# A change to a kernel

A Trainium2 kernel in Tile. Each change is traced through the code before it is run; then its result is given, and at the end why.

## The inputs

From the reference program:

~~~python
D_MODEL = 2048
BATCH = 1
SEQ = 512
DEPTH = 1
CHUNK = 64
N_META = 16
HEAD_DIM = 128
D_ATTN = D_MODEL // 2
ATTN_HEADS = D_ATTN // HEAD_DIM
POOL_WINDOWS = (2, 4, 8, 16)
N_POOL_GROUPS = len(POOL_WINDOWS)
D_POOL = D_MODEL // 2
POOL_GROUP_DIM = D_POOL // N_POOL_GROUPS
D_FF = 11 * D_MODEL // 4
CONV_WIDTH = 3
Q_BLOCK = 128
EPS = 1e-6
SPLIT_SIZES = (D_ATTN, D_ATTN, D_ATTN, ATTN_HEADS, D_POOL, D_MODEL, D_MODEL)
SPLIT_IDX = tuple(int(i) for i in np.cumsum(SPLIT_SIZES)[:-1])
D_IN = sum(SPLIT_SIZES)
F_OFF = 3 * D_ATTN
kernel_name = 'hybrid_fox_pool_convffn'
_drawn_inputs = setup_inputs
def setup_inputs(seed: int = 0) -> dict:
    key = jax.random.key(seed)
    ks = jax.random.split(key, 18)
    f32 = jnp.float32
    nrm = lambda k, shape, s: jax.random.normal(k, shape, f32) * s
    gain = lambda k, n: jnp.ones((DEPTH, n), f32) + nrm(k, (DEPTH, n), 0.02)
    b_in = nrm(ks[4], (DEPTH, D_IN), 0.02)
    f_bias = jax.random.uniform(ks[5], (DEPTH, ATTN_HEADS), f32, 1.0, 5.0)
    b_in = b_in.at[:, F_OFF:F_OFF + ATTN_HEADS].add(f_bias)
    return {
        'x': nrm(ks[0], (BATCH, SEQ, D_MODEL), 1.0),
        'meta_tokens': nrm(ks[1], (N_META, D_MODEL), 1.0),
        'mix_pre_g': gain(ks[2], D_MODEL),
        'w_in': nrm(ks[3], (DEPTH, D_MODEL, D_IN), D_MODEL ** -0.5),
        'b_in': b_in,
        'w_attn_o': nrm(ks[6], (DEPTH, D_ATTN, D_MODEL), D_ATTN ** -0.5),
        'pool_w': nrm(ks[7], (DEPTH, N_POOL_GROUPS, POOL_GROUP_DIM, POOL_GROUP_DIM), POOL_GROUP_DIM ** -0.5),
        'pool_scale': jnp.ones((DEPTH, D_POOL), f32) + nrm(ks[8], (DEPTH, D_POOL), 0.1),
        'w_pool_o': nrm(ks[9], (DEPTH, D_POOL, D_MODEL), D_POOL ** -0.5),
        'w_out': nrm(ks[10], (DEPTH, D_MODEL, D_MODEL), D_MODEL ** -0.5),
        'mix_post_g': gain(ks[11], D_MODEL),
        'ffn_pre_g': gain(ks[12], D_MODEL),
        'w_ffn_up': nrm(ks[13], (DEPTH, D_MODEL, 2 * D_FF), D_MODEL ** -0.5),
        'ffn_conv_w': nrm(ks[14], (DEPTH, CONV_WIDTH, 2 * D_FF), CONV_WIDTH ** -0.5),
        'ffn_conv_b': nrm(ks[15], (DEPTH, 2 * D_FF), 0.02),
        'w_ffn_down': nrm(ks[16], (DEPTH, D_FF, D_MODEL), D_FF ** -0.5),
        'ffn_post_g': gain(ks[17], D_MODEL),
    }
def setup_inputs(seed=0):
    import zlib
    import numpy as np
    out = dict(_drawn_inputs(seed))
    spreads = {}
    factors = {'mix_pre_g': 2.981,
     'mix_post_g': 3.519,
     'ffn_pre_g': 3.493,
     'ffn_conv_b': 3.475,
     'ffn_post_g': 4.884}
    for name, (base, spread) in spreads.items():
        noise = np.random.default_rng([zlib.crc32(name.encode()), seed]).standard_normal(out[name].shape)
        drawn = base * np.exp(spread * noise) if base else spread * noise
        out[name] = __import__('jax').numpy.asarray(drawn.astype(out[name].dtype))
    for name, factor in factors.items():
        out[name] = (out[name] * factor).astype(out[name].dtype)
    return out
~~~

## The kernel

This version passes the check below.

~~~python
from contextlib import ExitStack
import concourse.bass as bass
import concourse.tile as tile
from concourse import mybir
from concourse._compat import with_exitstack
F32 = mybir.dt.float32
F32R = mybir.dt.float32r
AF = mybir.ActivationFunctionType
OP = mybir.AluOpType
AX = mybir.AxisListType
PSUM = bass.MemoryType.PSUM
DRAM = bass.MemoryType.DRAM
RAW, HI, LO = 6, 4, 4
LOOK = 3
NOUT = 6
P = 128
D = 2048
KT = D // P
META = 16
SEQ = 512
L = META + SEQ
T0 = META - 2
NT = L - T0
NA = 258
NB = 256
HB = T0 + NA
H2 = L - NA
XN = L // 2
HK = KT // 2
H = 8
DFF = 5632
FT = DFF // P
GRP = 4
NG = FT // GRP
EPS = 1e-6
NF = 64
NEG = -1e30
SCALE = P ** -0.5
C_BIN = 0
C_G = [64, 80, 96, 112]
C_W = 128
C_B = C_W + 3 * 88
C_PS = C_B + 88
C_BF = C_PS + 8
C_N = C_BF + 1
def f32(ap):
    return ap.bitcast(F32)
@with_exitstack
def block(ctx, tc, xT, win, wf, wao, wpw, wpo, wout, wup, wdn, consts, out):
    nc = tc.nc
    ctx.enter_context(tc.manual_schedule())
    act, dve, pool, pe = nc.scalar, nc.vector, nc.gpsimd, nc.tensor
    cp = ctx.enter_context(tc.tile_pool(name="const", bufs=1))
    fp = ctx.enter_context(tc.tile_pool(name="act", bufs=NF))
    wp = ctx.enter_context(tc.tile_pool(name="wts", bufs=2))
    sp = ctx.enter_context(tc.tile_pool(name="small", bufs=4))
    psum = ctx.enter_context(ExitStack())
    dp = ctx.enter_context(tc.tile_pool(name="dram", bufs=1, space=DRAM))
    def F(name, dt=F32, n=L):
        return fp.tile([P, n], dt, name=name, tag="F")
    banks = []
    def psum_banks(name, single):
        psum.close()
        banks[:] = psum.enter_context(tc.tile_pool(name=name, bufs=8, space=PSUM)), single
    def mm_ps(name):
        return banks[0].tile([P, 1024], F32, name=name, tag="mm", bufs=3)
    def s_ps(name):
        return banks[0].tile([P, 512], F32, name=name, tag="s", bufs=banks[1])
    psum_banks("psum", 8)
    cs = cp.tile([P, C_N], F32, name="cs")
    def col(i, n=1):
        return cs[:, i:i + n]
    order = []
    NC = 4
    qkv = [t for h in range(H) for t in (h, 8 + h, 16 + h)]
    xpairs = list(zip(qkv[NC::2], qkv[NC + 1::2]))
    gates = [(32 + i, 33 + i) for i in range(0, 32, 2)]
    for i in range(4):
        xpairs += [(24 + 2 * i, 25 + 2 * i)] + gates[4 * i:4 * i + 4]
    order += [("in", m) for m in qkv[:NC]]
    order += [("pair", ("in", a), ("in", b)) for a, b in xpairs]
    order += [("pw",)] + [("po", j) for j in range(8)] + [("ao", j) for j in range(8)]
    out_steps = [(i, (0, 1)) for i in range(2, NOUT)] + [(i, (0,)) for i in (0, 1)]
    out_steps += [(i, (0,)) for i in range(NOUT, KT)] + [(i, (1,)) for i in (0, 1, *range(NOUT, KT))]
    order += [("out", i) for i, _ in out_steps]
    NH = 6
    KE, KX = 5, 5
    ups = lambda f0, f1: [("up", s * FT + f) for f in range(f0, f1) for s in (0, 1)]
    order += ups(0, NH) * 2
    order += [("pair", ("up", f), ("up", FT + f)) for f in range(NH, FT)]
    order += [("dn", g, m) for g in range(NG) for m in range(4)]
    srcs = {
        "in": lambda m: win[m], "ao": lambda c: wao[c], "pw": lambda: wpw, "po": lambda c: wpo[c],
        "out": lambda m: wout[m], "up": lambda m: wup[m], "dn": lambda g, m: wdn[g, m],
    }
    loads, units, base = [], [], []
    for key in order:
        base.append(len(units))
        if key[0] == "pair":
            at0 = len(loads)
            for src in key[1:]:
                loads += [(srcs[src[0]](src[1]), c) for c in (0, 1024)]
            units += [(i, at0) for i in ("11", "12", "S2", "S1", "S3", "S4", "22")]
        else:
            for c in (0, 1024):
                units.append(("", len(loads)))
                loads.append((srcs[key[0]](*key[1:]), c))
    raws, sources, ready, sums = {}, {}, {}, {}
    at = {"load": 0, "sum": 0, "hi": 0, "lo": 0, "use": 0, "live": 0}
    NU = len(units)
    NL = len(loads)
    def load_next():
        n = at["load"]
        if n < NL:
            src, c = loads[n]
            raw = wp.tile([P, 1024], F32, name="wraw", tag="wraw", bufs=RAW)
            nc.sync.dma_start(raw, src[:, c:c + 1024])
            raws[n] = raw
            at["load"] += 1
            at["live"] += 1
    def raw_of(n):
        while at["load"] <= n:
            load_next()
        return raws.get(n)
    def drop(n):
        del raws[n]
        at["live"] -= 1
    def load_ahead():
        while at["load"] < NL and at["live"] < RAW:
            load_next()
    def make_source():
        i = at["sum"]
        kind, n = units[i]
        if kind == "":
            sources[i] = raw_of(n)
        else:
            a11, a12, a21, a22 = (raw_of(n + j) for j in range(4))
            if kind == "S2":
                for name in ("S1", "S2"):
                    sums[name] = wp.tile([P, 1024], F32, name="wsum", tag="wsum", bufs=2)
                dve.tensor_tensor(sums["S1"], a21, a22, op=OP.add)
                dve.tensor_tensor(sums["S2"], sums["S1"], a11, op=OP.subtract)
            elif kind == "S3":
                dve.tensor_tensor(a21, a11, a21, op=OP.subtract)
                drop(n)
            elif kind == "S4":
                dve.tensor_tensor(a12, a12, sums["S2"], op=OP.subtract)
            sources[i] = {"11": a11, "12": a12, "S3": a21, "S4": a12, "22": a22}.get(kind) or sums[kind]
        at["sum"] += 1
    def make_hi():
        i = at["hi"]
        while at["sum"] <= i:
            make_source()
        ready[i] = [wp.tile([P, 1024], F32R, name="whi", tag="whi", bufs=HI)]
        act.copy(ready[i][0], sources[i])
        at["hi"] += 1
    def make_lo():
        i = at["lo"]
        while at["hi"] <= i:
            make_hi()
        lo = wp.tile([P, 1024], F32R, name="wlo", tag="wlo", bufs=LO)
        dve.tensor_tensor(lo, sources.pop(i), f32(ready[i][0]), op=OP.subtract)
        ready[i].append(lo)
        kind, n = units[i]
        last = {"": 0, "S3": 2, "S4": 1, "22": 3}.get(kind)
        if last is not None:
            drop(n + last)
        at["lo"] += 1
    def prepare(n, ahead=1, ahead2=None):
        n = min(n, NU - 8)
        while at["lo"] < n:
            make_lo()
            for step, d, make in (("sum", 2 * ahead if ahead2 is None else ahead2, make_source), ("hi", ahead, make_hi)):
                if at[step] < min(at["lo"] + d, NU - 8):
                    make()
    def weights(*key, ahead=1):
        n = at["use"]
        assert order[n] == key, (order[n], key)
        at["use"] += 1
        u = base[n]
        prepare(u + (LOOK if ahead else 1), ahead)
        if ahead:
            load_ahead()
        def w(t):
            if t >= 8 and ahead:
                prepare(u + 1 + LOOK)
                load_ahead()
            c = P * (t % 8)
            hi, lo = ready[u + t // 8]
            return hi[:, c:c + P], lo[:, c:c + P]
        return w
    def pair_weights(*key):
        n = at["use"]
        assert order[n] == ("pair", *key), (order[n], key)
        at["use"] += 1
        u = base[n]
        def unit(i):
            prepare(u + i + 1 + LOOK, 0, 1)
            load_ahead()
            hi, lo = ready[u + i]
            return lambda k: (hi[:, P * k:P * (k + 1)], lo[:, P * k:P * (k + 1)])
        return unit
    def last_weights(i):
        at["quarter"] = at.get("quarter", 2 * NL - 16)
        while at["quarter"] < min(2 * NL, 2 * NL - 16 + i + 5):
            q = at["quarter"]
            raw = raw_of(q // 2)[:, 512 * (q % 2):512 * (q % 2 + 1)]
            hi, lo = F("dh", F32R, 512), F("dl", F32R, 512)
            split(raw, hi, lo)
            last_w.append((hi, lo))
            at["quarter"] += 1
            if q % 2:
                drop(q // 2)
            load_ahead()
        return last_w[i]
    last_w = []
    class Side:
        def __init__(self):
            self.gens, self.wait = [], 0.0
        def add(self, gen):
            self.gens.append(gen)
        def tick(self, us):
            if self.gens:
                self.wait -= us
            while self.gens and self.wait <= 0:
                try:
                    self.wait += next(self.gens[0])
                except StopIteration:
                    self.gens.pop(0)
        def finish(self):
            while self.gens:
                self.wait = 0.0
                self.tick(0.0)
    side, side2 = Side(), Side()
    def split(src, hi, lo):
        act.copy(hi, src)
        dve.tensor_tensor(lo, src, f32(hi), op=OP.subtract)
    def mm3(parts, nk, w, x, more=False):
        us = sum(3 * (xs.stop - xs.start) / 2330.0 for _, xs in parts)
        for k in range(nk):
            wh, wl = w(k)
            xh, xl = x(k)
            for j, (a, b) in enumerate(((wh, xh), (wh, xl), (wl, xh))):
                for po, xs in parts:
                    pe.matmul(po, a, b[:, xs], start=k == 0 and j == 0 and not more,
                              stop=k == nk - 1 and j == 2, skip_group_check=more)
            side.tick(us)
            side2.tick(us)
    ones = cp.tile([P, P], F32, name="ones")
    pool.memset(ones, 1.0)
    ident = cp.tile([P, P], F32, name="ident")
    pool.affine_select(ident, ones, [[1, P]], OP.is_equal, 0.0, base=0, channel_multiplier=-1)
    def rstd_from(accs, dst, n):
        a, s = F("rs_a", n=n), F("rs_s", n=n)
        m = n // 2 if n > 512 else n
        for c in (slice(i, i + m) for i in range(0, n, m)):
            ps = s_ps("ps_rs")[:, :m]
            for j, t in enumerate(accs):
                pe.matmul(ps, ones, t[:, c], start=j == 0, stop=j == len(accs) - 1)
            dve.tensor_scalar(a[:, c], ps, 1.0 / D, EPS, op0=OP.mult, op1=OP.add)
        act.activation(s, a, AF.Sqrt)
        dve.reciprocal(dst, s)
        dve.tensor_tensor(s, a, dst, op=OP.mult)
        dve.scalar_tensor_tensor(s, s, -0.5, dst, op0=OP.mult, op1=OP.mult)
        dve.scalar_tensor_tensor(dst, s, 1.5, dst, op0=OP.add, op1=OP.mult)
    FULL = [(slice(248, 512), slice(0, 264)), (slice(512, 776), slice(264, 528))]
    TAIL = [(slice(254, 512), slice(T0, HB)), (slice(512, 768), slice(HB, L))]
    wfr = cp.tile([P, KT * H + KT], F32, name="wfr")
    xr = [F("xr") for _ in range(KT)]
    nc.sync.dma_start(wfr, wf)
    for k in range(KT):
        nc.sync.dma_start(xr[k], xT[k])
        if k in (1, 7, 13, 15):
            load_next()
        if k == 2:
            nc.sync.dma_start(cs, consts)
    warm = sp.tile([P, 1], F32, name="warm", bufs=1)
    dve.memset(warm, 0.0)
    act.activation(warm, warm, AF.Identity)
    wf_s2 = [wp.tile([P, 8, P], F32R, name="wf_s", tag="wlo", bufs=LO) for _ in range(2)]
    wfr3 = wfr[:, :KT * H].rearrange("p (k m) -> p k m", m=H)
    dve.memset(f32(wf_s2[0]), 0.0)
    pool.memset(f32(wf_s2[1]), 0.0)
    def split_f(t):
        src = wfr3[:, 8 * t:8 * t + 8]
        act.copy(wf_s2[t][:, :, 0:H], src)
        dve.tensor_tensor(wf_s2[t][:, :, 32:32 + H], src, f32(wf_s2[t][:, :, 0:H]), op=OP.subtract)
    xb = {}
    def split_x(k, g):
        for parts in (((0, 0, XN), (1, XN, L)) if k < HK else ((2, 0, L),)):
            e, c0, c1 = parts
            if e < 2:
                t = F("xb", F32R)
                hi, lo = t[:, :XN], t[:, XN:]
                xb[e, k] = hi, lo
            else:
                hi, lo = F("xh", F32R), F("xl", F32R)
                for n in range(2):
                    c = slice(XN * n, XN * (n + 1))
                    xb[n, k] = hi[:, c], lo[:, c]
            act.activation(hi, xr[k][:, c0:c1], AF.Identity, scale=g)
            dve.scalar_tensor_tensor(lo, xr[k][:, c0:c1], g, f32(hi), op0=OP.mult, op1=OP.subtract)
    def x_step(pss, w, k):
        for j, (a, b) in enumerate(((0, 0), (0, 1), (1, 0))):
            for e in range(2):
                pe.matmul(pss[e], w[a], xb[e, k][b], start=k == 0 and j == 0, stop=k == KT - 1 and j == 2)
    xacc = [F("acc"), F("acc")]
    sq = {}
    def square_sum(k):
        if k >= 2:
            (pool if k % 2 else dve).tensor_tensor(xacc[k % 2], xacc[k % 2], sq.pop(k), op=OP.add)
    pf, pq = ([s_ps(n)[:, :XN] for _ in range(2)] for n in ("pf", "pq"))
    w_f = lambda k: wf_s2[k // 8][:, k % 8]
    w_q = None
    for k in range(KT):
        g = wfr[:, KT * H + k:KT * H + k + 1]
        if k == 0:
            split_f(0)
        split_x(k, g)
        if k == 1:
            w_q = weights("in", 0, ahead=0)
            split_f(1)
        if k < 2:
            act.activation(xacc[k], xr[k], AF.Square)
        else:
            sq[k] = F("sq")
            if k % 2:
                pool.tensor_tensor(sq[k], xr[k], xr[k], op=OP.mult)
            else:
                act.activation(sq[k], xr[k], AF.Square)
        if k >= 3:
            square_sum(k - 3)
        for j in range(2):
            for e in range(2):
                pe.matmul(pf[e], w_f(k), xb[e, k][j], start=k == 0 and j == 0, stop=k == KT - 1 and j == 1)
        for kk in ((), (0, 1))[k == 1] if k < 2 else (k,):
            x_step(pq, w_q(kk), kk)
        if k == 7:
            make_lo()
    for k in range(KT - 3, KT):
        square_sum(k)
    rstd = cp.tile([P, L], F32, name="rstd")
    c_dram = dp.tile([H, L], F32, name="c_dram")
    ccol = cp.tile([P, 4, H], F32, name="ccol")
    ccol2 = cp.tile([2, H], F32, name="ccol2")
    cmeta = cp.tile([2, H, META], F32, name="cmeta")
    def norm_x():
        dve.tensor_tensor(xacc[0], xacc[0], xacc[1], op=OP.add)
        yield 8.0
        rstd_from(xacc[:1], rstd, L)
    def forget():
        fx, fa = (wp.tile([P, 1024], F32, name=n, tag="wsum", bufs=2)[:H, :L] for n in ("fx", "fa"))
        fb, fc = (F(n)[:H] for n in ("fb", "fc"))
        for e in range(2):
            c = slice(XN * e, XN * (e + 1))
            act.copy(fa[:, c], pf[e][32:32 + H])
            dve.tensor_tensor(fx[:, c], fa[:, c], pf[e][:H], op=OP.add)
        dve.tensor_tensor(fx, fx, rstd[:H], op=OP.mult)
        act.activation(fx, fx, AF.Identity, bias=cs[:H, C_BF:C_BF + 1])
        act.activation(fa, fx, AF.Abs)
        yield 1.0
        act.activation(fa, fa, AF.Exp, scale=-1.0)
        dve.tensor_scalar(fb, fa, 1.0, None, op0=OP.add)
        act.activation(fc, fb, AF.Ln)
        yield 1.0
        dve.tensor_scalar(fb, fb, -1.0, None, op0=OP.add)
        dve.tensor_tensor(fa, fa, fb, op=OP.subtract)
        dve.tensor_tensor(fc, fc, fa, op=OP.add)
        dve.scalar_tensor_tensor(fx, fx, 0.0, fc, op0=OP.min, op1=OP.subtract)
        yield 1.0
        cur, nxt = fx, fa
        sh = 1
        while sh < L:
            dve.tensor_copy(nxt[:, :sh], cur[:, :sh])
            dve.tensor_tensor(nxt[:, sh:], cur[:, sh:], cur[:, :L - sh], op=OP.add)
            cur, nxt = nxt, (fb if nxt is fa else fa)
            sh *= 2
            yield 1.0
        nc.gpsimd.dma_start(c_dram, cur)
        nc.gpsimd.dma_start(cmeta, c_dram[:, :META].unsqueeze(0).to_broadcast([2, H, META]))
        yield 1.0
    def forget_columns():
        cur = F("fc")[:H]
        nc.gpsimd.dma_start(cur, c_dram)
        pc = s_ps("pc")
        for i in range(4):
            pe.transpose(pc[:, 8 * i:8 * i + 8], cur[:, META + P * i:META + P * (i + 1)], ident[:H, :H])
        dve.tensor_copy(ccol, pc[:, :32].rearrange("p (i h) -> p i h", h=H))
        pc2 = s_ps("pc2")
        pe.transpose(pc2[:2, :H], cur[:, T0:META], ident[:H, :H])
        dve.tensor_copy(ccol2, pc2[:2, :H])
    def strassen(keys, blocks, n, skip=0, late=None):
        unit = pair_weights(*keys)
        a, b, c = (s_ps(x)[:, :n] for x in ("pua", "pub", "puc"))
        zg, zv = F("z"), F("z")
        def product(i, ps, block, more=False):
            mm3([(ps, slice(0, n))], HK, unit(i), blocks[block], more)
        gl, gr, vl, vr = zg[:, :n], zg[:, n:2 * n - skip], zv[:, :n], zv[:, n:2 * n - skip]
        p5 = sp.tile([P, XN], F32, name="snap", tag="snap", bufs=1)[:, :n]
        product(0, a, "11")
        act.copy(gl, a)
        product(1, b, "21")
        if late:
            side.add(late)
        product(2, a, "T2", True)
        act.copy(gr, a[:, skip:])
        dve.tensor_tensor(gl, gl, b, op=OP.add)
        product(3, c, "T1")
        act.copy(p5, c)
        product(4, a, "T3", True)
        act.copy(vr, a[:, skip:])
        product(5, c, "22", True)
        dve.tensor_tensor(vr, vr, p5[:, skip:], op=OP.add)
        product(6, a, "T4", True)
        act.copy(vl, a)
        dve.tensor_tensor(gr, gr, c[:, skip:], op=OP.add)
        return zg, zv
    xts = {}
    qkv_dram = dp.tile([24, P, L], F32, name="qkv_dram")
    sig_dram = dp.tile([32, P, L], F32, name="sig_dram")
    d_dram = dp.tile([8, P, L], F32, name="d_dram")
    def sums_of_x(ks):
        for k in ks:
            for i in (k, HK + k):
                act.activation(xr[i], xr[i], AF.Identity, scale=wfr[:, KT * H + i:KT * H + i + 1])
            yield 2.0
            (b11, b12), (b21, b22) = ((xr[i][:, :XN], xr[i][:, XN:]) for i in (k, HK + k))
            dve.tensor_tensor(b11, b12, b11, op=OP.subtract)
            dve.tensor_tensor(b12, b22, b12, op=OP.subtract)
            h13, h24 = F("h13", F32R), F("h24", F32R)
            act.copy(h13, xr[k])
            dve.tensor_tensor(b22, b22, b11, op=OP.subtract)
            dve.tensor_tensor(b21, b21, b22, op=OP.subtract)
            act.copy(h24, xr[HK + k])
            yield 2.0
            for names, h, t in ((("T1", "T3"), h13, xr[k]), (("T4", "T2"), h24, xr[HK + k])):
                lo = F("lt", F32R)
                dve.tensor_tensor(lo, t, f32(h), op=OP.subtract)
                for j, name in enumerate(names):
                    c = slice(XN * j, XN * (j + 1))
                    xts[name, k] = h[:, c], lo[:, c]
            yield 2.0
    def pools(j, u):
        win_ = 2 << (j // 2)
        a, sh, v = u, 1, 0
        while sh < win_:
            b = F("us")
            if win_ < 16:
                v += sh
                dve.tensor_tensor(b[:, v:], a[:, v:], a[:, v - sh:L - sh], op=OP.add)
            else:
                dve.tensor_copy(b[:, :sh], a[:, :sh])
                dve.tensor_tensor(b[:, sh:], a[:, sh:], a[:, :L - sh], op=OP.add)
            a, sh = b, sh * 2
            yield 2.5
        d = F("d")
        dve.scalar_tensor_tensor(d[:, T0:], a[:, T0:], 1.0 / win_, u[:, T0:], op0=OP.mult, op1=OP.subtract)
        if win_ == 16:
            dve.scalar_tensor_tensor(d[:, T0:T0 + 1], a[:, T0:T0 + 1], 1.0 / (T0 + 1), u[:, T0:T0 + 1],
                                     op0=OP.mult, op1=OP.subtract)
        nc.gpsimd.dma_start(d_dram[j][:, T0:], d[:, T0:])
        yield 2.0
    def x_out(m, z):
        yield 1.0
        if m not in qkv[:NC]:
            dve.tensor_tensor(z, z, rstd, op=OP.mult)
            yield 2.0
        act.activation(z, z, AF.Identity if m < 32 else AF.Sigmoid, bias=col(C_BIN + m))
        if 24 <= m < 32:
            side2.add(pools(m - 24, z))
        else:
            nc.gpsimd.dma_start(qkv_dram[m] if m < 24 else sig_dram[m - 32], z)
            yield 2.0
    def x_evac(m, pss):
        z = F("z")
        for e in range(2):
            c = slice(XN * e, XN * (e + 1))
            dve.tensor_tensor(z[:, c], pss[e], rstd[:, c], op=OP.mult)
        side.add(x_out(m, z))
    def d_loads():
        for j in range(8):
            t = F("d")
            nc.sync.dma_start(t[:, T0:], d_dram[j][:, T0:])
            ds.append(t)
        yield 0.1
    ds = []
    XBLOCKS = {"11": lambda k: xb[0, k], "21": lambda k: xb[0, HK + k], "22": lambda k: xb[1, HK + k]}
    XBLOCKS.update({n: lambda k, n=n: xts[n, k] for n in ("T1", "T2", "T3", "T4")})
    side.add(norm_x())
    side2.add(sums_of_x(range(KX)))
    for m in qkv[1:NC]:
        w = weights("in", m)
        pss = [s_ps("pk")[:, :XN] for _ in range(2)]
        for k in range(KT):
            x_step(pss, w(k), k)
            for lane in (side, side2):
                lane.tick(6 * XN / 2330.0)
        if m == qkv[1]:
            side.finish()
            x_evac(qkv[0], pq)
            side.add(forget())
        x_evac(m, pss)
    side2.finish()
    side2.add(sums_of_x(range(KX, HK)))
    side2.finish()
    for ma, mb in xpairs:
        last = (ma, mb) == xpairs[-1]
        za, zb = strassen((("in", ma), ("in", mb)), XBLOCKS, XN, late=d_loads() if last else None)
        side.add(x_out(ma, za))
        side.add(x_out(mb, zb))
    side.finish()
    side2.finish()
    psum_banks("psum2", 2)
    vmeta = cp.tile([P, H, META], F32, name="vmeta")
    ah, al = [None] * H, [None] * H
    s2 = cp.tile([2, H, META], F32, name="s2")
    def crow_load(h):
        crow = F("crow")
        nc.gpsimd.dma_start(crow, c_dram[h:h + 1, :].to_broadcast([P, L]))
        return crow
    def normalise(s, st, nk):
        dve.reciprocal(st[:, 3:4], st[:, 2:3])
        dve.tensor_scalar(s[:, :nk], s[:, :nk], st[:, 3:4], None, op0=OP.mult)
    def attention(h):
        raw = []
        for i in range(3):
            raw.append(F("qkv"))
            nc.sync.dma_start(raw[i], qkv_dram[8 * i + h])
        crow = crow_load(h)
        yield 3.0
        (qh, ql), (kh, kl) = parts = [(F(n + "h", F32R), F(n + "l", F32R)) for n in "qk"]
        for t, hl in zip(raw, parts):
            split(t, *hl)
        vT = raw[2]
        dve.tensor_copy(vmeta[:, h, :], vT[:, :META])
        ah[h], al[h] = F("ah", F32R), F("al", F32R)
        vh, vl = F("vh", F32R, SEQ), F("vl", F32R, SEQ)
        vmh = sp.tile([META, P], F32R, name="vmh", bufs=2)
        vml = sp.tile([META, P], F32R, name="vml", bufs=2)
        pv = s_ps("pv")
        for j in range(4):
            pe.transpose(pv[:, P * j:P * (j + 1)], vT[:, META + P * j:META + P * (j + 1)], ident)
        split(pv, vh, vl)
        pvm = s_ps("pvm")
        pe.transpose(pvm[:META, :P], vT[:, :META], ident)
        split(pvm[:META, :P], vmh, vml)
        yield 2.0
        p2 = s_ps("p2")
        for j, (a, b) in enumerate(((qh, kh), (qh, kl), (ql, kh))):
            pe.matmul(p2[:, :256], a[:, T0:T0 + P], b[:, :256], start=j == 0, stop=j == 2)
        dve.tensor_copy(s2[:, h, :], p2[:2, :META])
        yield 1.5
        probs = [None] * 4
        for i in (3, 2, 1, 0):
            q0 = META + P * i
            nk = q0 + P
            dd = F("dd")
            act.activation(dd[:, :nk], crow[:, :nk], AF.Identity, scale=-1.0, bias=ccol[:, i, h:h + 1])
            pool.affine_select(dd[:, q0:nk], dd[:, q0:nk], [[-1, P]], OP.is_ge, NEG, base=0, channel_multiplier=1)
            if i < 3:
                ps = s_ps("ps")
                parts = [(ps[:, :max(nk, 256)], slice(0, max(nk, 256)))]
                pss = ps[:, :nk]
            else:
                ps = mm_ps("ps3")
                parts = [(ps[:, po], xs) for po, xs in FULL]
                pss = ps[:, 248:776]
            for j, (a, b) in enumerate(((qh, kh), (qh, kl), (ql, kh))):
                for po, xs in parts:
                    pe.matmul(po, a[:, q0:nk], b[:, xs], start=j == 0, stop=j == 2)
            s = F("s")
            dve.scalar_tensor_tensor(s[:, :nk], pss, SCALE, dd[:, :nk], op0=OP.mult, op1=OP.add)
            st = sp.tile([P, 4], F32, name="st", bufs=6)
            dve.reduce_max(st[:, 0:1], s[:, :nk], axis=AX.X)
            dve.tensor_scalar(st[:, 1:2], st[:, 0:1], -1.0, None, op0=OP.mult)
            act.activation(s[:, :nk], s[:, :nk], AF.Exp, bias=st[:, 1:2], accum_out=st[:, 2:3])
            probs[i] = (s, st, nk)
            yield 2.6
            if i < 3:
                normalise(*probs[i + 1])
        normalise(*probs[0])
        yield 2.5
        pth, ptl = [None] * 4, [None] * 4
        for j in (3, 2, 1, 0):
            pt = (s_ps if j % 2 else mm_ps)("pt")
            for i in range(j, 4):
                pe.transpose(pt[:, P * i:P * (i + 1)], probs[i][0][:, META + P * j:META + P * (j + 1)], ident)
            hi, lo = F("pth", F32R, SEQ), F("ptl", F32R, SEQ)
            if j == 3:
                pool.memset(f32(hi[:, 256:384]), 0.0)
                pool.memset(f32(lo[:, 256:384]), 0.0)
            split(pt[:, P * j:512], hi[:, P * j:], lo[:, P * j:])
            pth[j], ptl[j] = hi, lo
            yield 1.4
        pm = s_ps("pm")
        for i in range(4):
            pe.transpose(pm[:META, P * i:P * (i + 1)], probs[i][0][:, :META], ident)
        mh, ml = F("pth", F32R, SEQ), F("ptl", F32R, SEQ)
        split(pm[:META], mh[:META], ml[:META])
        yield 3.0
        pa = s_ps("pa")
        steps = [(vmh, vml, mh[:META], ml[:META], 0)]
        for j in range(4):
            c = slice(P * j, P * (j + 1))
            steps.append((vh[:, c], vl[:, c], pth[j], ptl[j], min(P * j, 256)))
        for n, (a, b, c, d, q0) in enumerate(steps):
            for j, (u, w) in enumerate(((a, c), (a, d), (b, c))):
                pe.matmul(pa[:, q0:], u, w[:, q0:], start=n == 0 and j == 0, stop=n == 4 and j == 2)
        split(pa, ah[h][:, META:], al[h][:, META:])
        yield 0
    def meta_queries():
        d2 = cp.tile([2, H, META], F32, name="d2")
        dve.tensor_tensor(d2, ccol2.unsqueeze(2).to_broadcast([2, H, META]), cmeta, op=OP.subtract)
        dve.scalar_tensor_tensor(s2, s2, SCALE, d2, op0=OP.mult, op1=OP.add)
        pool.affine_select(s2, s2, [[0, H], [-1, META]], OP.is_ge, NEG, base=T0, channel_multiplier=1)
        m2 = cp.tile([2, H], F32, name="m2")
        z2 = cp.tile([2, H], F32, name="z2")
        dve.reduce_max(m2, s2, axis=AX.X)
        dve.tensor_tensor(s2, s2, m2.unsqueeze(2).to_broadcast([2, H, META]), op=OP.subtract)
        act.activation(s2, s2, AF.Exp)
        dve.reduce_sum(z2, s2, axis=AX.X)
        dve.reciprocal(z2, z2)
        dve.tensor_tensor(s2, s2, z2.unsqueeze(2).to_broadcast([2, H, META]), op=OP.mult)
        mask = cp.tile([P, H, 2], F32, name="mask")
        m1 = cp.tile([P, H, 2], F32, name="m1")
        on = ones[:, :16].rearrange("p (h q) -> p h q", q=2)
        pool.affine_select(m1, on, [[-META, H], [0, 2]], OP.is_ge, 0.0, base=0, channel_multiplier=1)
        pool.affine_select(mask, m1, [[META, H], [0, 2]], OP.is_ge, 0.0, base=META - 1, channel_multiplier=-1)
        yield 4.0
        pt = s_ps("pt2")
        pe.transpose(pt[:, :2], s2.rearrange("q h k -> q (h k)"), ident[:2, :2])
        bd = cp.tile([P, H, 2], F32, name="bd")
        dve.tensor_tensor(bd, pt[:, :2].unsqueeze(1).to_broadcast([P, H, 2]), mask, op=OP.mult)
        vm = cp.tile([P, P], F32, name="vm")
        pvm = s_ps("pvm2")
        pe.transpose(pvm[:, :P], vmeta.rearrange("p h k -> p (h k)"), ident)
        dve.tensor_copy(vm, pvm[:, :P])
        yield 4.0
        pa = s_ps("pa2")
        pe.matmul(pa[:, :16], vm, bd.rearrange("p h q -> p (h q)"), start=True, stop=True)
        for h in range(H):
            split(pa[:, 2 * h:2 * h + 2], ah[h][:, T0:META], al[h][:, T0:META])
        yield 0
    def half_proj(name, w, i, xs_h, xs_l):
        ps = mm_ps(name)
        mm3([(ps[:, po], xs) for po, xs in TAIL], 8, lambda k: w(8 * (i % 2) + k), lambda k: (xs_h[k], xs_l[k]))
        return ps[:, 254:768]
    yh, yl = [], []
    dh, dl = {}, {}
    def pool_out(g, w):
        for a in range(2):
            ps = mm_ps("py")
            mm3([(ps[:, po], xs) for po, xs in TAIL], 2, lambda k: w(4 * g + 2 * a + k),
                lambda k: (dh[2 * g + k], dl[2 * g + k]))
            s = col(C_PS + 2 * g + a)
            hi, lo = F("yh", F32R), F("yl", F32R)
            act.activation(hi[:, T0:], ps[:, 254:768], AF.Identity, scale=s)
            dve.scalar_tensor_tensor(lo[:, T0:], ps[:, 254:768], s, f32(hi[:, T0:]), op0=OP.mult, op1=OP.subtract)
            yh.append(hi)
            yl.append(lo)
    for j, t in enumerate(ds):
        dh[j], dl[j] = F("dh", F32R), F("dl", F32R)
        split(t[:, T0:], dh[j][:, T0:], dl[j][:, T0:])
    ds.clear()
    def lane(n):
        yield 12.0 * n
        for h in range(n, H, 2):
            yield from attention(h)
        if n:
            yield from meta_queries()
    w = weights("pw")
    for g in range(4):
        pool_out(g, w)
        if g == 0:
            forget_columns()
    side.add(lane(0))
    side2.add(lane(1))
    po_dram = dp.tile([KT, P, L], F32, name="po_dram")
    sg = {}
    def gate_load(n):
        if n < 32:
            sg[n] = F("sg")
            nc.sync.dma_start(sg[n], sig_dram[n])
    gate_load(16)
    gate_load(17)
    for j in range(KT):
        if j % 2 == 0:
            w = weights("po", j // 2)
        ps = half_proj("ppo", w, j, yh, yl)
        gate_load(18 + j)
        t = sg.pop(16 + j)
        dve.tensor_tensor(t[:, T0:], t[:, T0:], ps, op=OP.mult)
        nc.gpsimd.dma_start(po_dram[j][:, T0:], t[:, T0:])
    side.finish()
    side2.finish()
    mh, ml = [], []
    pl = {}
    def sum_load(j):
        if j < KT:
            gate_load(j)
            pl[j] = F("pl")
            nc.sync.dma_start(pl[j][:, T0:], po_dram[j][:, T0:])
    sum_load(0)
    sum_load(1)
    for j in range(KT):
        if j % 2 == 0:
            w = weights("ao", j // 2)
        sum_load(j + 2)
        ps = half_proj("pao", w, j, ah, al)
        m, p = sg.pop(j), pl.pop(j)
        dve.tensor_tensor(m[:, T0:], m[:, T0:], ps, op=OP.mult)
        dve.tensor_tensor(m[:, T0:], m[:, T0:], p[:, T0:], op=OP.add)
        mh.append(F("mh", F32R))
        ml.append(F("ml", F32R))
        split(m[:, T0:], mh[j][:, T0:], ml[j][:, T0:])
    HALF = [(0, NA, T0), (H2 - T0, NA, H2)]
    r_dram = dp.tile([KT, P, SEQ], F32, name="r_dram")
    h_dram = dp.tile([2, KT, P, NA], F32, name="h_dram")
    act_dram = dp.tile([FT, P, SEQ], F32, name="act_dram")
    z_dram = dp.tile([2 * NH, P, NA], F32, name="z_dram")
    hb = [[], []]
    mix = [[None] * KT for _ in range(2)]
    macc = [None, None]
    def mixer_out(i, es):
        w = weights("out", i)
        if len(es) == 2:
            big = mm_ps("pw2")
            pss = [big[:, :NA], big[:, 512:512 + NA]]
        else:
            pss = [s_ps("pw")[:, :NA]]
        mm3([(ps, slice(HALF[e][2], HALF[e][2] + NA)) for e, ps in zip(es, pss)], KT, w,
            lambda k: (mh[k], ml[k]))
        for e, ps in zip(es, pss):
            if mix[e][i] is None:
                both = F("mix", n=2 * NA)
                mix[e][i & ~1], mix[e][i | 1] = both[:, :NA], both[:, NA:]
            act.activation(mix[e][i], ps, AF.Identity, scale=col(C_G[1] + i))
            sq = F("sq2", n=NA)
            act.activation(sq, ps, AF.Square)
            if macc[e] is None:
                macc[e] = sq
            else:
                dve.tensor_tensor(macc[e], macc[e], sq, op=OP.add)
    def mixer_norm(e, mix, acc, pace, pace2):
        o, n, c = HALF[e]
        yield 4.0
        rs1, rs2, acc2 = F("rs1", n=NA), F("rs2", n=NA), F("acc3", n=NA)
        xs = [None] * (KT + 3)
        def x_load(i):
            if i < KT:
                xs[i] = F("x2", n=NA)
                nc.sync.dma_start(xs[i], xT[i][:, c:c + n])
        for i in range(3):
            x_load(i)
        rstd_from([acc], rs1, n)
        sqs = [None] * KT
        skip = 2 * e or META - T0
        for i in range(KT + 2):
            yield pace
            if i < KT:
                t = mix[i]
                dve.tensor_tensor(t, t, rs1, op=OP.mult)
            if i > 2:
                (dve if i % 2 else pool).tensor_tensor(acc2, acc2, sqs[i - 2], op=OP.add)
            if i < KT:
                pool.tensor_tensor(t, t, xs[i], op=OP.add)
                xs[i] = None
                x_load(i + 3)
                nc.sync.dma_start(r_dram[i][:, c + skip - META:c + n - META], t[:, skip:])
            if 1 <= i <= KT:
                sqs[i - 1] = F("sq3", n=NA) if i > 1 else acc2
                act.activation(sqs[i - 1], mix[i - 1], AF.Square)
        yield 2.0
        rstd_from([acc2], rs2, n)
        for i in range(KT + 2):
            yield pace2
            if i > 1:
                hl = hb[e][i - 2]
                dve.tensor_tensor(hl[:, NA:], mix[i - 2], f32(hl[:, :NA]), op=OP.subtract)
            if i < KT:
                t = mix[i]
                dve.scalar_tensor_tensor(t, t, col(C_G[2] + i), rs2, op0=OP.mult, op1=OP.mult)
            if 1 <= i <= KT:
                hl = F("h2", F32R, 2 * NA)
                act.copy(hl[:, :NA], mix[i - 1])
                nc.sync.dma_start(h_dram[e, i - 1], mix[i - 1])
                hb[e].append(hl)
    for n, (i, es) in enumerate(out_steps):
        mixer_out(i, es)
        if n == KT - 1:
            side.finish()
            side.add(mixer_norm(0, mix[0], macc[0], 1.7, 1.5))
    side.finish()
    side.add(mixer_norm(1, mix[1], macc[1], 1.7, 1.5))
    psum_banks("psum3", 8)
    ts = {}
    def sums_of_h(ks):
        for k in ks:
            t13, t24 = F("t13", n=2 * NA), F("t24", n=2 * NA)
            for t, parts in ((t13, ((0, k), (1, k))), (t24, ((1, HK + k), (0, HK + k)))):
                for j, (e, i) in enumerate(parts):
                    nc.sync.dma_start(t[:, NA * j:NA * (j + 1)], h_dram[e, i])
            yield 3.0
            b11, b12, b22, b21 = t13[:, :NA], t13[:, NA:], t24[:, :NA], t24[:, NA:]
            dve.tensor_tensor(b11, b12, b11, op=OP.subtract)
            dve.tensor_tensor(b12, b22, b12, op=OP.subtract)
            h13, h24 = F("h13", F32R, 2 * NA), F("h24", F32R, 2 * NA)
            act.copy(h13, t13)
            dve.tensor_tensor(b22, b22, b11, op=OP.subtract)
            dve.tensor_tensor(b21, b21, b22, op=OP.subtract)
            act.copy(h24, t24)
            yield 2.0
            for names, h, t in ((("T1", "T3"), h13, t13), (("T2", "T4"), h24, t24)):
                lo = F("lt", F32R, 2 * NA)
                dve.tensor_tensor(lo, t, f32(h), op=OP.subtract)
                for j, name in enumerate(names):
                    ts[name, k] = h[:, NA * j:NA * (j + 1)], lo[:, NA * j:NA * (j + 1)]
            yield 1.5
    def h_block(e, k):
        hl = hb[e][k]
        return hl[:, :NA], hl[:, NA:]
    BLOCKS = {
        "11": lambda k: h_block(0, k), "21": lambda k: h_block(0, HK + k), "22": lambda k: h_block(1, HK + k),
        "T1": lambda k: ts["T1", k], "T2": lambda k: ts["T2", k],
        "T3": lambda k: ts["T3", k], "T4": lambda k: ts["T4", k],
    }
    yacc = [None] * KT
    def combine(zg, zv, f):
        v, g = F("cv", n=SEQ), F("cv", n=SEQ)
        ms = ((zg, g, f), (zv, v, FT + f))
        for z, a, m in ms:
            act.activation(a, z[:, 2:NT], AF.Identity, scale=col(C_W + 2 * 88 + m), bias=col(C_B + m))
        yield 2.2
        for z, a, m in ms:
            dve.scalar_tensor_tensor(a, z[:, 1:NT - 1], col(C_W + 88 + m), a, op0=OP.mult, op1=OP.add)
            dve.scalar_tensor_tensor(a, z[:, 0:SEQ], col(C_W + m), a, op0=OP.mult, op1=OP.add)
            yield 2.8
        act.activation(g, g, AF.Gelu_apprx_tanh)
        yield 2.8
        dve.tensor_tensor(g, g, v, op=OP.mult)
        nc.gpsimd.dma_start(act_dram[f], g)
        yield 0.1
    def up_half(e, n, m):
        w = weights("up", m)
        ps = s_ps("pu0")[:, :NA]
        z = F("z") if e else F("z0", n=NA)
        if e:
            nc.sync.dma_start(z[:, :NA], z_dram[n])
        mm3([(ps, slice(0, NA))], KT, w, lambda k: h_block(e, k))
        if e:
            act.copy(z[:, NA:NT], ps[:, 2:])
        else:
            act.copy(z, ps)
            nc.gpsimd.dma_start(z_dram[n], z)
        return z
    for e in range(2):
        if e == 1:
            side.finish()
            side2.add(sums_of_h(range(KE)))
        for f in range(NH):
            zg, zv = (up_half(e, 2 * f + j, j * FT + f) for j in (0, 1))
            if e == 1:
                side.add(combine(zg, zv, f))
    side2.finish()
    side2.add(sums_of_h(range(KE, HK)))
    side2.finish()
    acts = [[] for _ in range(NG)]
    def act_group(g):
        ys = []
        for f in range(GRP * g, GRP * (g + 1)):
            y = F("y", n=SEQ)
            nc.sync.dma_start(y, act_dram[f])
            ys.append(y)
        yield 3.0
        for y in ys:
            hi, lo = F("fh", F32R, SEQ), F("fl", F32R, SEQ)
            split(y, hi, lo)
            acts[g].append((hi, lo))
            yield 2.0
    for f in range(NH, FT):
        zg, zv = strassen((("up", f), ("up", FT + f)), BLOCKS, NA, 2, act_group(0) if f == FT - 1 else None)
        side.add(combine(zg, zv, f))
    def down(g, m4, xs, c0, n, sink):
        w = weights("dn", g, m4)
        for a in range(4):
            ps = s_ps("pd")
            mm3([(ps[:, :n], slice(c0, c0 + n))], GRP, lambda k: w(4 * a + k), lambda k: xs[k])
            sink(4 * m4 + a, ps[:, :n])
    def accumulate(i, ps):
        if yacc[i] is None:
            yacc[i] = F("yacc", n=SEQ)
            act.copy(yacc[i], ps)
        else:
            dve.tensor_tensor(yacc[i], yacc[i], ps, op=OP.add)
    for g in range(NG - 1):
        side.finish()
        side.add(act_group(g + 1))
        assert len(acts[g]) == GRP
        for m4 in range(4):
            down(g, m4, acts[g], 0, SEQ, accumulate)
        acts[g] = None
    side.finish()
    def final(c0, accs):
        rr = []
        def r_load(n):
            while len(rr) < min(n, KT // 2):
                i = 2 * len(rr)
                rr.append(F("rr", n=SEQ))
                nc.sync.dma_start(rr[-1].rearrange("p (a n) -> p a n", a=2),
                                  r_dram[i:i + 2, :, c0:c0 + 256].rearrange("a p n -> p a n"))
        r_load(KT // 2 if c0 else 4)
        yield 4.0
        rs3 = F("rs3", n=256)
        rstd_from(accs, rs3, 256)
        ys = [yacc[i][:, c0:c0 + 256] for i in range(KT)]
        def scale(eng, i):
            if c0:
                eng.tensor_tensor(ys[i], ys[i], rs3, op=OP.mult)
            else:
                dve.scalar_tensor_tensor(ys[i], ys[i], col(C_G[3] + i), rs3, op0=OP.mult, op1=OP.mult)
        def add_out(eng, i):
            eng.tensor_tensor(ys[i], ys[i], rr[i // 2][:, 256 * (i % 2):256 * (i % 2) + 256], op=OP.add)
            nc.sync.dma_start(out[i][:, c0:c0 + 256], ys[i])
        for i in range(0, KT - 1, 3):
            for f in (scale, add_out):
                for j, eng in enumerate((dve, dve, pool) if c0 else (dve, pool, pool)):
                    f(eng, i + j)
            r_load(i // 2 + 5)
            yield 2.2
        for f in (scale, add_out):
            f(dve, KT - 1)
    act.activation(warm, warm, AF.Sqrt)
    wl_ = [None] * KT
    for e in range(2):
        c0 = 256 * e
        acc = F("acc4", n=256)
        accs, todo = [acc], []
        def square(i, y):
            sq = F("sq4", n=256) if i else acc
            act.activation(sq, y, AF.Square)
            if e:
                act.activation(y, y, AF.Identity, scale=col(C_G[3] + i))
            if i >= KT - 3:
                accs.append(sq)
            elif i:
                (dve if i % 2 else pool).tensor_tensor(acc, acc, sq, op=OP.add)
        for i in range(KT):
            if e == 0:
                wl_[i] = last_weights(i)
            wh, wl = wl_[i]
            ps = s_ps("pd")
            mm3([(ps[:, :256], slice(c0, c0 + 256))], GRP,
                lambda k: (wh[:, P * k:P * (k + 1)], wl[:, P * k:P * (k + 1)]), lambda k: acts[NG - 1][k])
            y = yacc[i][:, c0:c0 + 256]
            dve.tensor_tensor(y, y, ps[:, :256], op=OP.add)
            todo.append((i, y))
            if i >= 2:
                square(*todo.pop(0))
        for t in todo:
            square(*t)
        side.add(final(c0, accs))
    side.finish()
_ORDER = ["xT", "win", "wf", "wao", "wpw", "wpo", "wout", "wup", "wdn", "consts"]
def _arrange(inputs):
    import numpy as np
    a = {k: np.asarray(v) for k, v in inputs.items()}
    r = np.concatenate([a["meta_tokens"], a["x"][0]], axis=0)
    w_in, b_in = a["w_in"][0], a["b_in"][0]
    cols = np.r_[0:3072, 3080:8200]
    def stationary(w):
        k, m = w.shape
        return w.reshape(k // P, P, m // P, P).transpose(2, 1, 0, 3)
    def pairs(w):
        s = stationary(w)
        return s.reshape(s.shape[0] // 2, 2, P, s.shape[2], P).transpose(0, 2, 1, 3, 4)
    def vec(v):
        return v.reshape(-1, P).T
    wd = a["w_ffn_down"][0].reshape(NG, GRP, P, 4, 4, P).transpose(0, 3, 2, 4, 1, 5)
    bf = np.zeros((P, 1), b_in.dtype)
    bf[:H, 0] = b_in[3072:3080]
    consts = np.concatenate(
        [vec(b_in[cols])] + [vec(a[n]) for n in ("mix_pre_g", "mix_post_g", "ffn_pre_g", "ffn_post_g")]
        + [vec(a["ffn_conv_w"][0][j]) for j in range(3)] + [vec(a["ffn_conv_b"][0]), vec(a["pool_scale"][0]), bf],
        axis=1)
    pw = np.stack([stationary(a["pool_w"][0][g]).transpose(1, 0, 2, 3) for g in range(4)])
    res = {
        "xT": r.T.reshape(KT, P, L),
        "win": stationary(w_in[:, cols]).reshape(64, P, 2048),
        "wf": np.concatenate([w_in[:, 3072:3080].reshape(KT, P, H).transpose(1, 0, 2).reshape(P, KT * H),
                              vec(a["mix_pre_g"][0])], axis=1),
        "wao": pairs(a["w_attn_o"][0]).reshape(8, P, 2048),
        "wpw": pw.transpose(1, 0, 2, 3, 4).reshape(P, 2048),
        "wpo": pairs(a["w_pool_o"][0]).reshape(8, P, 2048),
        "wout": stationary(a["w_out"][0]).reshape(KT, P, 2048),
        "wup": stationary(a["w_ffn_up"][0]).reshape(2 * FT, P, 2048),
        "wdn": wd.reshape(NG, 4, P, 2048),
        "consts": consts,
    }
    return {k: np.ascontiguousarray(v) for k, v in res.items()}
def kernel(**inputs):
    import numpy as np
    import concourse.bacc as bacc
    from concourse.bass_utils import run_bass_kernel_spmd
    arrays = _arrange(inputs)
    nc = bacc.Bacc("TRN2", target_bir_lowering=False, num_devices=1)
    args = [nc.dram_tensor(n, arrays[n].shape, F32, kind="ExternalInput").ap() for n in _ORDER]
    out = nc.dram_tensor("out", (KT, P, SEQ), F32, kind="ExternalOutput").ap()
    with tile.TileContext(nc) as tc:
        block(tc, *args, out)
    r = run_bass_kernel_spmd(nc, [arrays], core_ids=[0])
    got = r.results[0]["out"]
    return np.ascontiguousarray(got.transpose(2, 0, 1).reshape(1, SEQ, D))
~~~

## The check

Each version is built for the chip and then run in the instruction-level simulator with its race detector on. The run must end, and the outputs must be finite and agree with the reference within bounds. A version can fail by a data race, a semaphore race, a deadlock, NaN or inf, wrong values, a read of memory that it has not written, or a refusal by the build. The simulator fills memory that was never written with NaN and refuses most reads of bytes that still belong to an earlier tile. Tile gives a tile its slot at its first write; tiles of one tag take their slots in the order in which the code first writes them, while other ready work may be reordered; a deadlock over slots is found when the kernel is built.

## Change 1, to the kernel above

~~~diff
--- before.py
+++ after.py
@@ -452,7 +452,7 @@
                 dve.tensor_copy(b[:, :sh], a[:, :sh])
                 dve.tensor_tensor(b[:, sh:], a[:, sh:], a[:, :L - sh], op=OP.add)
             a, sh = b, sh * 2
-            yield 2.5
+            yield 1.5
         d = F("d")
         dve.scalar_tensor_tensor(d[:, T0:], a[:, T0:], 1.0 / win_, u[:, T0:], op0=OP.mult, op1=OP.subtract)
         if win_ == 16:
@@ -460,23 +460,26 @@
                                      op0=OP.mult, op1=OP.subtract)
         nc.gpsimd.dma_start(d_dram[j][:, T0:], d[:, T0:])
         yield 2.0
-    def x_out(m, z):
+    def x_out(*mz, scaled=False):
         yield 1.0
-        if m not in qkv[:NC]:
-            dve.tensor_tensor(z, z, rstd, op=OP.mult)
-            yield 2.0
-        act.activation(z, z, AF.Identity if m < 32 else AF.Sigmoid, bias=col(C_BIN + m))
-        if 24 <= m < 32:
-            side2.add(pools(m - 24, z))
-        else:
-            nc.gpsimd.dma_start(qkv_dram[m] if m < 24 else sig_dram[m - 32], z)
+        if not scaled:
+            for m, z in mz:
+                dve.tensor_tensor(z, z, rstd, op=OP.mult)
+                yield 1.5
+        yield 3.0 if 24 <= mz[0][0] < 32 else 6.0
+        for m, z in mz:
+            act.activation(z, z, AF.Identity if m < 32 else AF.Sigmoid, bias=col(C_BIN + m))
+            if 24 <= m < 32:
+                side2.add(pools(m - 24, z))
+            else:
+                nc.gpsimd.dma_start(qkv_dram[m] if m < 24 else sig_dram[m - 32], z)
             yield 2.0
     def x_evac(m, pss):
         z = F("z")
         for e in range(2):
             c = slice(XN * e, XN * (e + 1))
             dve.tensor_tensor(z[:, c], pss[e], rstd[:, c], op=OP.mult)
-        side.add(x_out(m, z))
+        side.add(x_out((m, z), scaled=True))
     def d_loads():
         for j in range(8):
             t = F("d")
@@ -506,8 +509,7 @@
     for ma, mb in xpairs:
         last = (ma, mb) == xpairs[-1]
         za, zb = strassen((("in", ma), ("in", mb)), XBLOCKS, XN, late=d_loads() if last else None)
-        side.add(x_out(ma, za))
-        side.add(x_out(mb, zb))
+        side.add(x_out((ma, za), (mb, zb)))
     side.finish()
     side2.finish()
     psum_banks("psum2", 2)
~~~

### Trace

**Step 1. The diff, hunk by hunk.**
- `pools`: the yield per doubling goes from 2.5 to 1.5. Tiles `us` and `d` (tag F) are traced sooner on `side2`.
- `x_out`: takes one or more `(m, z)` pairs plus `scaled`. Unscaled tiles are multiplied by `rstd`. A new yield of 3.0 or 6.0 precedes the activations. It touches `z` (tag F), `qkv_dram` and `sig_dram`.
- `x_evac`: passes `scaled=True`. This covers m = 0, 8, 16, 1.
- The `xpairs` loop: one generator per pair instead of two.

**Step 2. Values in `x_out`.** The old test `m not in qkv[:NC]` skipped the multiply exactly for the tiles from `x_evac`, which had already multiplied by `rstd`. The new flag skips the same four. Pairs take `rstd` once, then the bias. Both members of a pair fall in one class (qkv, pool or gate), so `mz[0][0]` describes both. The conditional yield parses as `yield (3.0 if ... else 6.0)`. Values are preserved.

**Step 3. Are the `d_dram` writes traced before `d_loads`?** A strassen has 56 ticks of 3*264/2330 = 0.340 us, 19.0 us in all. The last pool pair is followed by four gate pairs. Its `x_out` adds the two `pools` at about 7.3 and 9.3 us, and each `pools` of window 16 takes 4*1.5 + 2 = 8 us. Both end near 23 us. `d_loads` is added in the fourth gate strassen, beyond 57 us. The writes come first.

**Step 4. F slots during `xpairs`.** Still needed are `xb[0,k]` (8 tiles), the hi and lo tiles for k >= 8 (16), and `xts` (32), 56 together. Eight of NF = 64 remain. For a pool pair the live set is at most two old `z`, two new `z` and two `us`, so 6. A gate pair takes 1+3+6+4 = 14 us against 19 us, so no backlog grows. This fits.

**Step 5. F slots at `sums_of_x(range(KX, HK))`.** The slower `x_out` leaves the z of m = 8, 16, 1 and the tile `fb` live here. At k = 7 there are 24 + 28 + 2 `xr` + 2 h + 1 `lt` = 57, plus 4 = 61. Around the start of the third pass: at most 32 `xb` + 12 `xts` + 10 `xr` + 2 h + 1 `lt` = 57, plus two z and `fb` = 60. Both stay under 64.

**Step 6. What else is delayed behind the longer `x_out`?** After the pass of `qkv[1]` the code runs `side.finish()`, `x_evac(qkv[0], pq)`, `side.add(forget())`, then `x_evac(m, pss)`. `side` is first-in first-out, so `forget` starts only when `x_out` of m = 0 has ended. Before the change that took 1.0 + 2.0 = 3.0. Now it takes 1.0 + 6.0 + 2.0 = 9.0, as m = 0 is not in 24..31.

`forget` holds `fx, fa = (wp.tile(..., tag="wsum", bufs=2) ...)`. That tag has two slots, shared with `sums["S1"]` and `sums["S2"]` in `make_source`. Question: is `fa` past its last access when S2 is first written?

**Step 7. Life of `fa`.** `forget` yields 1.0 three times, then doubles with sh = 1, 2, ..., 512, ten trips of 1.0. Trip 1 reads `fx` and writes `fa`, trip 2 writes `fb`, trip 3 writes `fa`, and so on. Trip 9 writes `fa`, trip 10 reads `fa` and writes `fb`. So `fx` ends at trip 1 and `fa` at trip 10.

Ticks in these passes are 6*264/2330 = 0.680 us, with `wait` at 0 after `side.finish()`. Trip 10 is due at (x_out length) + 3 + 9:
- before: 15.0 us, tick 23 (15.64; tick 22 gives 14.96);
- after: 21.0 us, tick 31 (21.07).

Ticks count from the start of the pass for `qkv[2]`.

**Step 8. When S2 is written.** The four single matrices have units 0..7, and the first pair starts at unit 8: 8 = "11", 9 = "12", 10 = "S2". After the first projection `make_lo` at k == 7 leaves lo = hi = sum = 2. `weights` for `qkv[1]` (u = 2) calls `prepare(5, 1)`. Each trip makes one lo and one further source, giving lo 3, 4, 5 and sum 4, 5, 6, so sum = lo + 1.
- t = 8 of `qkv[1]`: `prepare(6)`, sum 7.
- `qkv[2]`, u = 4: `prepare(7)`, sum 8; at t = 8, `prepare(8)`, sum 9.
- `qkv[3]`, u = 6: `prepare(9)`, sum 10; at t = 8, `prepare(10)`, sum 11.

The last call makes unit 10. Its branch `if kind == "S2"` writes `sums["S1"]` and then `sums["S2"]`, both on `dve`. The call `w(8)` comes after 16 + 8 = 24 ticks. The old code had trip 10 at tick 23, one tick ahead, which agrees with its passing.

**Step 9. State after 24 ticks in the new version.** The elapsed time is 16.3 us. `x_out` ended at 9 and the doublings began at 12, so trip 5 (due at 16) is the latest traced. Trips 6 to 10 are still to come, and they read and write `fa`. Slot 1 (formerly `fx`) goes to S1. Slot 2 still belongs to `fa`, so the first write of S2 needs `fa` released.

That release needs trip 10, a `dve.tensor_tensor` placed later in the code on the same engine. Under `tc.manual_schedule()` the written order stands, and the Trainium skill's page on PSUM gives VectorE's queue as strict FIFO. The S2 write waits on an instruction behind it.

Could the later work run first? Trips 6 to 10 need no new tile, so a free reorder would avoid the cycle. The call to `manual_schedule` argues against one, although its internals are not printed.

**Step 10. Remaining places.** The pair-level `x_out` puts no two-slot tile in play. DRAM writes to `qkv_dram` and `sig_dram` are merely later, and `side.finish()` precedes their readers. The weight pipeline is otherwise unchanged.

**Step 11. Weighing.** The one fault is the `wsum` cycle. `fa` is needed until tick 31, while S2 demands its slot after tick 24. It depends on trace order only, so it is the same on every run. Numbers, DRAM order and F slots hold. The forecast is a slot deadlock, expected to be found at the build.

Verdict before the run: it deadlocks (chance of passing: 5 in 100).

### Result

The version deadlocked.

~~~text
DeadlockException: Deadlock detected!
Tile wraw_982 (needed by I-983, InstDMACopy from kernel.py::117) is waiting for a slot of tag 'wraw' (without tag= or offset=, a tile's tag is its name) of pool 'wts' (bufs=6); all of that tag's slots are held by wraw_461, wraw_463, wraw_465, wraw_536, wraw_623, wraw_693.
Tile wsum_857 (needed by I-859, InstTensorTensor from kernel.py::142) is waiting for a slot of tag 'wsum' (without tag= or offset=, a tile's tag is its name) of pool 'wts' (bufs=2); all of that tag's slots are held by fa_736, wsum_856.
If the tiles on a line above must be live at the same time, raise bufs= for their tag or give some of them another tag.
  line 1010, in kernel: with tile.TileContext(nc) as tc:
~~~

## Trying a fix

Steps 6 to 9 found this: `wsum_857` is S2, and the two `wsum` slots are held by `fa_736` and S1, `wsum_856`; `wraw_982` likely waits behind them. The unconditional 6.0 yield also delays scaled tiles, hence `forget`. A repair can confine that yield to the pairs.

~~~diff
--- before.py
+++ after.py
@@ -467,5 +467,5 @@
                 dve.tensor_tensor(z, z, rstd, op=OP.mult)
                 yield 1.5
-        yield 3.0 if 24 <= mz[0][0] < 32 else 6.0
+            yield 3.0 if 24 <= mz[0][0] < 32 else 6.0
         for m, z in mz:
             act.activation(z, z, AF.Identity if m < 32 else AF.Sigmoid, bias=col(C_BIN + m))
~~~

With the yield inside `if not scaled:`, m = 0 again takes 3.0, so trip 10 of `forget` falls at tick 23, before S2 after tick 24; the margin is one tick, as in the passing version. Pairs keep their 14 us inside a 19 us strassen. A spilling second pool needs about seven of the eight free F slots, so a hidden slot deadlock is the remaining, small risk. Chance of passing: 93 in 100.

The patched version passed the check.

The pass confirms that a 3.0 us `x_out` for scaled tiles lifts the slot cycle; it shows nothing of a chip, where the patched version was not run. The patch cures the fault for the check and gives up only the added 6.0 on the four scaled tiles. The forecast's "tick 23" and "margin is one tick" are false: `norm_x` leaves `wait` at -0.16, so trip 10 falls at tick 22, two before the S2 write after tick 24. Its "about seven" F slots is too high, as it counts tiles before their first write: the spilling pool's `d` is traced by tick 6 of that strassen, while `zg` is first written after tick 8 and `zv` later still, so the need is six at most.

## Why change 1 failed

A slot frees only after its holder's last access, and tiles of one tag are first written in code order; the message, where `fa_736` still holds its slot, agrees with the first part, and the check's text gives the second. A holder whose last reader stands behind the waiting write on one in-order engine therefore never lets go if no other slot of the tag can come free; here the other one is held by S1, which the S2 write reads. Before the change the `x_out` ahead of `forget` was short enough that trip 10, the last read of `fa`, was written before S2.

On a chip. The build stops while the instructions are being ordered, so no program exists and nothing reaches a chip.

The trace in hindsight. Steps 6 to 9 decided it. Step 7 is wrong that `wait` is 0 after `side.finish()`. `norm_x` ends by itself at tick 12 of the `qkv[1]` pass and leaves `wait` at 8 - 12*0.680 = -0.16, and `finish` does nothing when `gens` is empty. The due times of 15 and 21 us therefore give ticks 22 and 31, so the old code, like the patched version, was two ticks ahead of `w(8)`, not the one tick of Step 8. The conclusion is unchanged.

Step 3 says of the two `pools` "Both end near 23 us". The first ends near 7.3 + 8 = 15.3 us and only the second near 23.3 us; its conclusion about `d_loads` stands.

Step 9 left open whether trips 6 to 10 could be reordered ahead of the S2 write, as the internals of `manual_schedule` are not printed. The result settles that they were not.

To carry over. When yields change in a generator on a first-in first-out side queue, recount when that generator and every generator behind it make their last access to a tile of a shared tag with few slots, and compare that with the tick at which the main code first writes the tile of that tag that needs the slot.
